# A change to a kernel

A Trainium2 kernel in raw Bass. Each change is traced through the code before it is run; then its result is given, and at the end why.

## The inputs

From the reference program:

~~~python
D_MODEL = 1024
BATCH = 1
SEQ = 4096
DEPTH = 1
DEC_BATCH = 1
DEC_SEQ = 2048
PAST_LEN = 128
HEAD_DIM = 64
N_ATTN_HEADS = 12
D_ATTN = N_ATTN_HEADS * HEAD_DIM
N_FOURIER_GROUPS = 4
FOURIER_GROUP = 64
D_FOURIER = N_FOURIER_GROUPS * FOURIER_GROUP
D_MIX = D_ATTN + D_FOURIER
D_IN_PROJ = 4 * D_ATTN + 2 * D_FOURIER
PATTERNS = ((128, 1), (512, 4), (2048, 16))
BLOCK = 64
N_BUCKETS = 32
MAX_DISTANCE = 1024
RMS_EPS = 1e-6
NEG = -1e30
kernel_name = "hybrid_dilated_attn_fnet_encoder"
_drawn_inputs = setup_inputs
def setup_inputs(seed: int = 0) -> dict:
    key = jax.random.key(seed)
    ks = jax.random.split(key, 10)
    f32 = jnp.float32
    x_prompt = jax.random.normal(ks[0], (BATCH, SEQ, D_MODEL), f32)
    x_sample = jax.random.normal(ks[1], (DEC_BATCH, DEC_SEQ, D_MODEL), f32)
    norm_g = 1.0 + 0.01 * jax.random.normal(ks[2], (DEPTH, D_MODEL), f32)
    w_in = jax.random.normal(ks[3], (DEPTH, D_MODEL, D_IN_PROJ), f32) * D_MODEL ** -0.5
    q_norm_g = 1.0 + 0.01 * jax.random.normal(ks[4], (DEPTH, HEAD_DIM), f32)
    k_norm_g = 1.0 + 0.01 * jax.random.normal(ks[5], (DEPTH, HEAD_DIM), f32)
    rel_bias = 0.1 * jax.random.normal(ks[6], (N_BUCKETS, N_ATTN_HEADS), f32)
    w_four = jax.random.normal(ks[7], (DEPTH, N_FOURIER_GROUPS, FOURIER_GROUP, FOURIER_GROUP), f32) * FOURIER_GROUP ** -0.5
    w_out = jax.random.normal(ks[8], (DEPTH, D_MIX, D_MODEL), f32) * D_MIX ** -0.5
    return {"x_prompt": x_prompt, "x_sample": x_sample, "norm_g": norm_g, "w_in": w_in,
            "q_norm_g": q_norm_g, "k_norm_g": k_norm_g, "rel_bias": rel_bias,
            "w_four": w_four, "w_out": w_out}
def setup_inputs(seed=0):
    import zlib
    import numpy as np
    out = dict(_drawn_inputs(seed))
    spreads = {}
    factors = {'norm_g': 8.0, 'q_norm_g': 8.0, 'k_norm_g': 8.0, 'rel_bias': 8.0}
    for name, (base, spread) in spreads.items():
        noise = np.random.default_rng([zlib.crc32(name.encode()), seed]).standard_normal(out[name].shape)
        drawn = base * np.exp(spread * noise) if base else spread * noise
        out[name] = __import__('jax').numpy.asarray(drawn.astype(out[name].dtype))
    for name, factor in factors.items():
        out[name] = (out[name] * factor).astype(out[name].dtype)
    return out
~~~

## The kernel

This version passes the check below. Parts that the changes do not touch are left out, as marked.

~~~python
import math
from contextlib import ExitStack
import numpy as np
import concourse.bass as bass
from concourse import mybir
from concourse.alu_op_type import AluOpType as ALU
F32 = mybir.dt.float32
F32R = mybir.dt.float32r
ACT = mybir.ActivationFunctionType
AX = mybir.AxisListType
P = 128
D = 1024
HD = 64
NH = 12
DA = NH * HD
NG = 4
DF = NG * HD
SEQS = (4096, 2048)
BASES = (0, 4096)
TOKENS = sum(SEQS)
TILES = TOKENS // P
KC = D // P
HALF = 2 * DA + DF
BANK = 512
BUCKETS = 32
# ... lines 26 to 28 left out
DILS = (1, 4, 16)
REACH = 64
LINE = 384
VW = HD + 1
VROW = (NH + 1) * VW
OROW = NH * VW + NH
PAIRS = NH // 2
N2 = 64
def t5_bucket(rel):
    half = BUCKETS // 2
# ... lines 39 to 44 left out
def constants():
    rel = np.arange(LINE) - (LINE // 2 - 1)
    onehot = np.zeros((BUCKETS + 1, len(DILS) * LINE), np.float32)
    for i, dil in enumerate(DILS):
        for j, r in enumerate(rel):
            row = t5_bucket(np.asarray(r * dil)) if abs(r) <= REACH else BUCKETS
# ... lines 51 to 65 left out
class Core:
    def __init__(self, nc, io):
        self.nc, self.io, self.keep = nc, io, ExitStack()
    def sb(self, stack, name, shape, dt=F32):
        return stack.enter_context(self.nc.sbuf_tensor(name, shape, dt))
    def ps(self, stack, name):
        return stack.enter_context(self.nc.psum_tensor(name, [P, BANK], F32))
    def sem(self, name):
        return self.keep.enter_context(self.nc.semaphore(name))
def build(nc, io):
    core = Core(nc, io)
    with core.keep:
        core.ident = core.sb(core.keep, "ident", [P, P])
        core.rstd_x = core.sb(core.keep, "rstd_x", [P, TILES])
        scratch = {"q": [TOKENS, DA], "k": [TOKENS, DA], "v": [TOKENS, VROW], "gate": [TOKENS, D],
                   "ab": [TOKENS, 2 * DF], "four": [TOKENS, DF], "line": [len(DILS), NH, P, LINE],
                   "o": [len(DILS), TOKENS, OROW],
                   "g_a": [2 * SEQS[0] // N2, N2 * DF], "g_b": [2 * SEQS[1] // N2, N2 * DF]}
        core.dram = {k: nc.dram_tensor("scratch_" + k, s, F32, kind="Internal").ap() for k, s in scratch.items()}
        with ExitStack() as tables:
            core.chan_w = core.sb(tables, "chan_w", [P, 2, 2 * P])
            setup(core)
            project(core, 0)
# ... lines 89 to 94 stand in the diff
    nc, io, dram = core.nc, core.io, core.dram
    loaded, cleared, mm_done, line_out, stored = (core.sem("setup_" + n) for n in
                                                  ("loaded", "cleared", "mm_done", "copied", "stored"))
    with ExitStack() as st:
        onehot = core.sb(st, "onehot", [BUCKETS + 1, len(DILS) * LINE])
        rel = core.sb(st, "rel", [BUCKETS + 1, NH])
        line = core.sb(st, "line", [NH, len(DILS) * LINE])
        chan = core.sb(st, "chan", [P, 2 * P])
        wf = core.sb(st, "wf", [P, 2, P])
        ps_line = [core.ps(st, f"ps_line{i}") for i in range(len(DILS))]
        ps_chan = [core.ps(st, f"ps_chan{i}") for i in range(2)]
        block = st.enter_context(nc.Block())
        n_loads = 4 + NG
        @block.gpsimd
        def _(pool):
            pool.memset(wf[:], 0.0).then_inc(cleared, 1)
            pool.memset(rel[:], 1.0).then_inc(cleared, 1)
        @block.sync
        def _(sp):
            sp.dma_start(core.ident[:], io["c_ident"]).then_inc(loaded, 16)
            sp.dma_start(onehot[:], io["c_onehot"]).then_inc(loaded, 16)
            sp.dma_start(chan[:], io["c_chan"]).then_inc(loaded, 16)
            sp.wait_ge(cleared, 2)
            sp.dma_start(rel[0:BUCKETS, :], io["rel_bias"]).then_inc(loaded, 16)
            for g in range(NG):
                lo = HD * (g % 2)
                sp.dma_start(wf[lo:lo + HD, g // 2, lo:lo + HD], io["w_four"][g]).then_inc(loaded, 16)
            sp.wait_ge(line_out, 1)
            for i in range(len(DILS)):
                sp.dma_start(dram["line"][i], line[:, i * LINE:(i + 1) * LINE].rearrange("h (a j) -> h a j", a=1)
                             .broadcast_to([NH, P, LINE])).then_inc(stored, 16)
            sp.wait_ge(stored, 16 * len(DILS))
# ... lines 127 to 137 left out
        def _(dve):
            dve.wait_ge(mm_done, len(DILS) + 2 * 2)
# ... lines 140 to 144 left out
def project(core, half):
    nc, io, dram = core.nc, core.io, core.dram
    name = lambda n: f"p{half}_{n}"
    S = lambda n: core.sem(name(n))
    w_in, w_hi_done, w_lo_done = [S("w_in0"), S("w_in1")], S("w_hi_done"), S("w_lo_done")
    gain_in, x_in, ones_done = S("gain_in"), [S("x_in0"), S("x_in1")], S("ones_done")
    sq_done, root_done, mean_done, h_done = S("sq_done"), S("root_done"), S("mean_done"), S("h_done")
    t_done, hi_done, lo_done = S("t_done"), S("hi_done"), S("lo_done")
# ... lines 153 to 157 left out
    stored = [S("stored0"), S("stored1")]
# ... lines 159 to 181 left out
    with ExitStack() as st:
        sb = lambda n, shape, dt=F32: core.sb(st, name(n), shape, dt)
        w_hi, w_lo = sb("w_hi", [P, KC, HALF], F32R), sb("w_lo", [P, KC, HALF], F32R)
        stage = [sb(f"stage{i}", [P, KC // 2, BANK]) for i in range(2)]
        gain = sb("gain", [P, KC])
# ... lines 187 to 190 left out
        if half == 0:
# ... lines 192 to 195 left out
            rows = [sb(f"qk{i}", [P, 2 * DA]) for i in range(2)]
            ab = [sb(f"ab{i}", [P, 2 * DF]) for i in range(2)]
            u, ut = sb("u", [P, DF]), sb("ut", [P, 2 * P])
        else:
            rows = [sb(f"v{i}", [P, VROW]) for i in range(2)]
            gate = [sb(f"gate{i}", [P, D]) for i in range(2)]
            expo, denom = sb("expo", [P, BANK]), sb("denom", [P, BANK])
        ps = [core.ps(st, name(f"ps{c}")) for c in range(4)]
        ps_t = [core.ps(st, name(f"ps_t{c}")) for c in range(4)]
# ... lines 205 to 211 left out
        def _(sp):
# ... lines 213 to 227 left out
            def step(t, s):
# ... lines 229 to 232 left out
                to = bass.ds(t * P, P)
# ... lines 234 to 244 left out
        def _(pe):
            def turn(t, s):
                pe.wait_ge(h_done, t + 1)
                if not early(t):
                    pe.wait_ge(lo_done, t * 2 - 2)
                for j in range(2):
                    for k in range(4):
                        ins = pe.transpose(ps_t[2 * s + j][:, k * P:(k + 1) * P],
                                           h[s][:, (4 * j + k) * P:(4 * j + k + 1) * P], core.ident[:])
                    ins.then_inc(t_done, 1)
            def product(t, s, c):
# ... lines 256 to 259 left out
                cols = slice(c * BANK, c * BANK + width[c])
                for k in range(KC):
                    for n, (a, b) in enumerate(((h_hi, w_hi), (h_hi, w_lo), (h_lo, w_hi))):
                        ins = pe.matmul(ps[c][:, 0:width[c]], a[s][:, k, :], b[:, k, cols],
                                        start=(k == 0 and n == 0), stop=(k == KC - 1 and n == 2))
                ins.then_inc(mm_done[c], 1)
            def turn_u(t):
                pe.wait_ge(u_done, t + 1)
                for j in range(2):
                    ins = pe.transpose(ps[3][:, DF + j * P:DF + (j + 1) * P], u[:, j * P:(j + 1) * P], core.ident[:])
# ... lines 270 to 340 left out
            def split_w(n):
                c, ks = units[n]
                act.wait_ge(w_in[n % 2], 16 * (n // 2 + 1))
                act.activation(w_hi[:, ks, c * BANK:c * BANK + width[c]], stage[n % 2][:, :, 0:width[c]],
                               ACT.Copy).then_inc(w_hi_done, 1)
# ... lines 346 to 357 left out
        def _(dve):
# ... lines 359 to 382 left out
            def split(t, s):
                for j in range(2):
                    dve.wait_ge(hi_done, t * 2 + j + 1)
                    for k in range(4):
                        kk = 4 * j + k
                        ins = dve.scalar_tensor_tensor(h_lo[s][:, kk, :], ps_t[2 * s + j][:, k * P:(k + 1) * P],
# ... lines 389 to 407 left out
            def silu(t, s, c, n):
                lo = 4 * HD if c == 1 else 0
                w = slice(lo, width[c])
                at = {3: DA, 1: 0, 2: 4 * HD}[c]
# ... lines 412 to 422 left out
            def step(t, s):
# ... lines 424 to 429 left out
                if half == 0:
                    for c in range(3):
# ... lines 432 to 435 left out
                        if c == 0:
                            dve.wait_ge(ut_done, t + 1)
                            dve.tensor_copy(ut[:], ps[3][:, DF:2 * DF]).then_inc(ut_copied, 1)
                        if c == 1:
                            dve.wait_ge(ab_done, t + 1)
                            dve.tensor_copy(ab[s][:], ps[3][:]).then_inc(out_done[3], 1)
# ... lines 442 to 446 left out
            def split_w(n):
                c, ks = units[n]
                cols = slice(c * BANK, c * BANK + width[c])
                dve.wait_ge(w_hi_done, n + 1)
                dve.tensor_tensor(w_lo[:, ks, cols], stage[n % 2][:, :, 0:width[c]], w_hi[:, ks, cols].bitcast(F32),
                                  ALU.subtract).then_inc(w_lo_done, 1)
# ... lines 453 to 458 left out
def fourier(core, name, seq, base):
    nc, io, dram = core.nc, core.io, core.dram
    S = lambda n: core.sem(f"four_{name}_{n}")
    n1 = seq // N2
    rows, quarter, pieces = 2 * n1, N2 * DF // 4, 4
    per_piece = quarter // BANK
    table_in, z_in, first_done, first_out = S("table_in"), [S(f"z_in{i}") for i in range(4)], S("first_done"), S("first_out")
    g_out, g_in = S("g_out"), [S(f"g_in{i}") for i in range(4)]
    second_done, second_out, stored = S("second_done"), S("second_out"), S("stored")
    with ExitStack() as st:
        sb = lambda n, shape: core.sb(st, f"four_{name}_{n}", shape)
# ... lines 470 to 473 left out
        ps = [core.ps(st, f"four_{name}_ps{i}") for i in range(8)]
# ... lines 475 to 478 left out
        groups = N2 * DF // BANK
        pairs = n1 // 2
        half_k = n1 // 2
        @block.sync
        def _(sp):
            sp.dma_start(first[:], io["c_first_" + name]).then_inc(table_in, 16)
            for i in range(pieces):
                for part in range(2):
                    sp.dma_start(z[part * n1:(part + 1) * n1, i * quarter:(i + 1) * quarter],
                                 tokens[part, :, i * N2 // 4:(i + 1) * N2 // 4, :]).then_inc(z_in[i], 16)
            sp.dma_start(second[:], io["c_second_" + name]).then_inc(table_in, 16)
# ... lines 490 to 494 left out
            for b in range(2):
                if b == 1:
                    sp.wait_ge(second_done, half_k // 2)
                for part in range(2):
                    sp.dma_start(g2[part * N2:(part + 1) * N2, :].rearrange("p (k c) -> p k c", c=DF),
                                 g_rows[part, :, b * half_k:(b + 1) * half_k, :]).then_inc(g_in[b], 16)
                sp.wait_ge(second_out, (b + 1) * half_k // 2)
                sp.dma_start(out[:, b * half_k:(b + 1) * half_k, :],
                             y.rearrange("p (k c) -> p k c", c=DF)[:, b * half_k:(b + 1) * half_k, :]).then_inc(stored, 16)
            sp.wait_ge(stored, 32)
        @block.tensor
        def _(pe):
            pe.wait_ge(table_in, 32)
# ... lines 508 to 514 left out
            pe.wait_ge(first_out, groups)
            for i in range(pairs):
# ... lines 517 to 520 left out
                for j in range(2):
                    k1 = 2 * i + j
                    kk = k1 % half_k
                    ins = pe.matmul(ps[i % 8][0:N2, j * DF:(j + 1) * DF], second[:, k1 * N2:(k1 + 1) * N2],
                                    g2[:, kk * DF:(kk + 1) * DF], start=True, stop=True)
                ins.then_inc(second_done, 1)
        @block.vector
        def _(dve):
            for i in range(groups):
                dve.wait_ge(first_done, i + 1)
                dve.tensor_copy(g[:, i * BANK:(i + 1) * BANK], ps[i % 8][0:rows, :]).then_inc(first_out, 1)
            for i in range(pairs):
                dve.wait_ge(second_done, i + 1)
                dve.tensor_copy(y[:, i * BANK:(i + 1) * BANK], ps[i % 8][0:N2, :]).then_inc(second_out, 1)
class Group:
    def __init__(self, dil, n, start, lo, hi):
# ... lines 537 to 542 stand in the diff
    lane = lambda i, d: i % d
    step = lambda i, d: i // d
    return [
        Group(1, 2, lambda i: i * a, *head),
        Group(1, 2, lambda i: i * b + (a - P), *tail),
        Group(1, a // P - 2, lambda i: i * P + P, *inner),
        Group(1, b // P - 2, lambda i: i * P + (a + P), *inner),
        Group(4, 4 * (a // P // 4 - 2), lambda i: step(i, 4) * (4 * P) + lane(i, 4) + 4 * P, *inner),
        Group(4, 4 * (b // P // 4 - 2), lambda i: step(i, 4) * (4 * P) + lane(i, 4) + (a + 4 * P), *inner),
        Group(4, 8, lambda i: step(i, 4) * a + lane(i, 4), *head),
        Group(4, 8, lambda i: step(i, 4) * b + lane(i, 4) + (a - 4 * P), *tail),
        Group(16, 16, lambda i: i, *head),
        Group(16, 16, lambda i: i + a // 2, *tail),
        Group(16, 16, lambda i: i + a, *alone),
    ]
# ... lines 558 to 580 stand in the diff
        ps_t, ps_p = core.ps(st, "att_ps_t"), core.ps(st, "att_ps_p")
        ps_s = [[core.ps(st, f"att_ps_s{i}{j}") for j in range(2)] for i in range(2)]
# ... lines 583 to 603 stand in the diff
        @block.sync
        def _(sp):
            sp.dma_start(gain_q[0:HD, :], io["q_norm_g"].rearrange("(p a) -> p a", a=1)).then_inc(table_in, 16)
# ... lines 607 to 775 stand in the diff
    mm_done, y_done, chain, stored = S("mm_done"), S("y_done"), S("chain"), [S("stored0"), S("stored1")]
    n_d = len(DILS)
    LOADS = n_d + 2
    LINKS = 11
    first = lambda t: isinstance(t, int) and t == 0
    early = lambda t: isinstance(t, int) and t < 2
    late = lambda t: isinstance(t, int) and t >= TILES - 2
    last = lambda t: isinstance(t, int) and t == TILES - 1
    def tiles(engine, step):
        step(0, 0)
        step(1, 1)
        with engine.Fori(1, TILES // 2 - 2) as it:
            step(it * 2, 0)
            step(it * 2 + 1, 1)
        for t in range(TILES - 4, TILES):
# ... lines 791 to 798 stand in the diff
        x = [sb(f"x{i}", [P, D]) for i in range(2)]
        least, shift, weight, part = (sb(n, [P, n_d, NH]) for n in ("least", "shift", "weight", "part"))
        total, inv = sb("total", [P, NH]), sb("inv", [P, NH])
        acc, term = sb("acc", [P, DA]), [sb(f"term{i}", [P, DA]) for i in range(2)]
        mix = [sb(f"mix{i}", [P, D]) for i in range(2)]
        m_hi = [sb(f"m_hi{i}", [P, KC, P], F32R) for i in range(2)]
        m_lo = [sb(f"m_lo{i}", [P, KC, P], F32R) for i in range(2)]
        y = [sb(f"y{i}", [P, D]) for i in range(2)]
        ps_t = [core.ps(st, f"out_ps_t{i}") for i in range(4)]
        ps_y = [core.ps(st, f"out_ps_y{i}") for i in range(4)]
        block = st.enter_context(nc.Block())
        @block.sync
        def _(sp):
            def load_rows(t, s):
                if not early(t):
                    sp.wait_ge(mix_done, t - 1)
                at = bass.ds(t * P, P)
                for i in range(n_d):
                    sp.dma_start(o[s][:, i, :], dram["o"][i, at, :]).then_inc(rows_in[s], 16)
                sp.dma_start(gate[s][:], dram["gate"][at, :]).then_inc(rows_in[s], 16)
                sp.dma_start(four[s][:], dram["four"][at, :]).then_inc(rows_in[s], 16)
# ... lines 820 to 829 stand in the diff
            load_rows(2, 0)
            def step(t, s):
                if not (isinstance(t, int) and t + 3 >= TILES):
                    load_rows(t + 3, 1 - s)
                sp.wait_ge(y_done, t * 2 + 2)
                sp.dma_start(io["y"][bass.ds(t * P, P), :], y[s][:]).then_inc(stored[s], 16)
                if not late(t):
                    load_x(t + 2, s)
            tiles(sp, step)
            for s in range(2):
                sp.wait_ge(stored[s], 16 * TILES // 2)
        @block.tensor
        def _(pe):
            def turn(t, s):
                pe.wait_ge(mix_done, t + 1)
                if not early(t):
                    pe.wait_ge(lo_done, t * 2 - 2)
                for j in range(2):
                    for k in range(4):
                        ins = pe.transpose(ps_t[2 * s + j][:, k * P:(k + 1) * P],
                                           mix[s][:, (4 * j + k) * P:(4 * j + k + 1) * P], core.ident[:])
                    ins.then_inc(t_done, 1)
            def step(t, s):
                pe.wait_ge(lo_done, t * 2 + 2)
                for c in range(2):
                    if not early(t):
                        pe.wait_ge(y_done, t * 2 + (c - 3))
                    for k in range(KC):
                        for n, (a, b) in enumerate(((m_hi, w_hi), (m_hi, w_lo), (m_lo, w_hi))):
                            ins = pe.matmul(ps_y[2 * s + c][:], a[s][:, k, :], b[:, k, c * BANK:(c + 1) * BANK],
                                            start=(k == 0 and n == 0), stop=(k == KC - 1 and n == 2))
                    ins.then_inc(mm_done, 1)
# ... lines 862 to 868 stand in the diff
            def weights(t):
                act.wait_ge(shift_done, t + 1)
                act.activation(weight[:], shift[:], ACT.Exp).then_inc(exp_done, 1)
            def first_term(t, s):
                act.wait_ge(share_done, t + 1)
                for h in range(NH):
                    ins = act.activation(acc[:, h * HD:(h + 1) * HD], o[s][:, 0, h * VW:h * VW + HD], ACT.Copy,
                                         scale=part[:, 0, h:h + 1])
                ins.then_inc(acc_done, 1)
            def split(t, s):
                for j in range(2):
                    act.wait_ge(t_done, t * 2 + j + 1)
                    if j == 0 and not early(t):
                        act.wait_ge(mm_done, t * 2 - 2)
                    ins = act.activation(m_hi[s][:, 4 * j:4 * j + 4, :],
                                         ps_t[2 * s + j][:].rearrange("p (k c) -> p k c", k=4), ACT.Copy)
                    ins.then_inc(hi_done, 1)
            def step(t, s):
                if not late(t):
                    weights(t + 2)
# ... lines 889 to 897 stand in the diff
            weights(1)
            first_term(1, 1)
# ... lines 900 to 909 stand in the diff
                def link(ins):
                    at[0] += 1
                    ins.then_inc(chain, 1)
                    dve.wait_ge(chain, links + at[0])
                dve.wait_ge(rows_in[s], (t - s) * (8 * LOADS) + 16 * LOADS)
                low = o[s][:, :, NH * VW:]
                heads = o[s][:, :, 0:NH * VW].rearrange("p i (h w) -> p i h w", w=VW)
                link(dve.tensor_tensor(least[:, 0, :], low[:, 0, :], low[:, 1, :], ALU.min))
                link(dve.tensor_tensor(least[:, 0, :], least[:, 0, :], low[:, 2, :], ALU.min))
                dve.tensor_tensor(shift[:], least[:, 0:1, :].broadcast_to([P, n_d, NH]), low,
                                  ALU.subtract).then_inc(shift_done, 1)
                dve.wait_ge(exp_done, t + 1)
                link(dve.tensor_tensor(part[:], weight[:], heads[:, :, :, HD], ALU.mult))
                link(dve.tensor_tensor(total[:], part[:, 0, :], part[:, 1, :], ALU.add))
                link(dve.tensor_tensor(total[:], total[:], part[:, 2, :], ALU.add))
                link(dve.reciprocal(inv[:], total[:]))
                dve.tensor_tensor(part[:], weight[:], inv[:].rearrange("p (a h) -> p a h", a=1).broadcast_to([P, n_d, NH]),
                                  ALU.mult).then_inc(share_done, 1)
                dve.wait_ge(share_done, t + 1)
                spread = lambda i: part[:, i, :].rearrange("p (h w) -> p h w", w=1).broadcast_to([P, NH, HD])
# ... lines 930 to 938 left out
                dve.tensor_tensor(mix[s][:, 0:DA], term[0][:], gate[s][:, 0:DA], ALU.mult).then_inc(mix_done, 1)
                assert at[0] == LINKS
            def split(t, s):
                for j in range(2):
                    dve.wait_ge(hi_done, t * 2 + j + 1)
                    dve.tensor_tensor(m_lo[s][:, 4 * j:4 * j + 4, :],
                                      ps_t[2 * s + j][:].rearrange("p (k c) -> p k c", k=4),
                                      m_hi[s][:, 4 * j:4 * j + 4, :].bitcast(F32), ALU.subtract).then_inc(lo_done, 1)
            def add_x(t, s, c):
                dve.wait_ge(mm_done, t * 2 + (c + 1))
                if c == 0:
                    if not early(t):
                        dve.wait_ge(stored[s], (t - s) * 8)
                    dve.wait_ge(x_in[s], (t - s) * 8 + 16)
                cols = slice(c * BANK, (c + 1) * BANK)
                dve.tensor_tensor(y[s][:, cols], ps_y[2 * s + c][:], x[s][:, cols], ALU.add).then_inc(y_done, 1)
# ... lines 955 to 965 left out
def kernel(x_prompt, x_sample, norm_g, w_in, q_norm_g, k_norm_g, rel_bias, w_four, w_out):
# ... lines 967 to 974 left out
    io = {k: nc.dram_tensor(k, a.shape, mybir.dt.from_np(a.dtype), kind="ExternalInput").ap()
          for k, a in arrays.items()}
    io["y"] = nc.dram_tensor("y", (TOKENS, D), F32, kind="ExternalOutput").ap()
# ... lines 978 to 980 left out
~~~

## The check

Each version is built for the chip and then run in the instruction-level simulator with its race detector on. The run must end, and the outputs must be finite and agree with the reference within bounds. A version can fail by a data race, a semaphore race, a deadlock, NaN or inf, wrong values, a read of memory that it has not written, or a refusal by the build. The simulator fills memory that was never written with NaN and refuses most reads of bytes that still belong to an earlier tile.

## Change 1, to the kernel above

~~~diff
--- before.py
+++ after.py
@@ -89,6 +89,7 @@
             project(core, 1)
         for name, seq, base in zip("ab", SEQS, BASES):
             fourier(core, name, seq, base)
+        core.w_out_hi, core.w_out_lo = (core.sb(core.keep, n, [P, KC, D], F32R) for n in ("w_out_hi", "w_out_lo"))
         attention(core)
         combine(core)
 def setup(core):
@@ -537,6 +538,18 @@
         self.dil, self.n, self.start, self.lo, self.w = dil, n, start, lo, hi - lo
         self.chunks = [min(P, self.w - at) for at in range(0, self.w, P)]
         self.loads = 1 + 2 * len(self.chunks)
+class Place:
+    def __init__(self, grp, i, s, base, before, following):
+        self.grp, self.i, self.s, self.base, self.before, self.following = grp, i, s, base, before, following
+        self.nr = i + base
+    def pair(self, p_):
+        return self.i * PAIRS + (self.base * PAIRS + p_)
+    def ahead(self, p_):
+        if p_ < PAIRS:
+            return self, p_
+        if not (isinstance(self.i, int) and self.i == self.grp.n - 1):
+            return Place(self.grp, self.i + 1, 1 - self.s, self.base, self.before, self.following), p_ - PAIRS
+        return self.following and (self.following, p_ - PAIRS)
 def tile_groups():
     a, b = SEQS
     inner, head, tail, alone = (0, 256), (64, 256), (0, 192), (64, 192)
@@ -558,23 +571,30 @@
 def attention(core):
     nc, io, dram = core.nc, core.io, core.dram
     S = lambda n: core.sem("att_" + n)
-    table_in, gain_done = S("table_in"), S("gain_done")
+    table_in, bias_in, gain_done, cleared = S("table_in"), [S(f"bias_in{i}") for i in range(3)], S("gain_done"), S("cleared")
+    w_in, w_hi_done, w_lo_done = S("w_in"), S("w_hi_done"), S("w_lo_done")
+    hi_done = S("hi_done")
     rows_in, stored = [S("rows_in0"), S("rows_in1")], [S("stored0"), S("stored1")]
     waited = S("waited")
     turned, qk_copied, scored, biased = S("turned"), S("qk_copied"), S("scored"), S("biased")
     exp_done, p_turned, p_copied, pv_done, o_copied = (S(n) for n in
                                                        ("exp_done", "p_turned", "p_copied", "pv_done", "o_copied"))
     with ExitStack() as st:
-        sb = lambda n, shape: core.sb(st, "att_" + n, shape)
+        sb = lambda n, shape, dt=F32: core.sb(st, "att_" + n, shape, dt)
         bias = sb("bias", [P, len(DILS), NH, 2 * P])
-        gain_q, gain_k = sb("gain_q", [P, 1]), sb("gain_k", [P, 1])
-        gain = sb("gain", [P, 2, P])
+        gain_q, gain_k, gain = sb("gain_q", [P, 1]), sb("gain_k", [P, 1]), sb("gain", [P, 1])
+        zeros = sb("zeros", [P, 2, P])
         q = [sb(f"q{i}", [P, DA]) for i in range(2)]
         k = [sb(f"k{i}", [P, 2, DA]) for i in range(2)]
         v = [sb(f"v{i}", [P, 2, VROW]) for i in range(2)]
         o = [sb(f"o{i}", [P, OROW]) for i in range(2)]
-        q_t = [sb(f"q_t{i}", [P, 2, P]) for i in range(2)]
-        k_t = [sb(f"k_t{i}", [P, 2 * P]) for i in range(2)]
+        stage = sb("stage", [P, KC, D])
+        q_hi = [sb(f"q_hi{i}", [P, 2, P], F32R) for i in range(2)]
+        q_lo = [sb(f"q_lo{i}", [P, 2, P], F32R) for i in range(2)]
+        k_hi = [sb(f"k_hi{i}", [P, 2 * P], F32R) for i in range(2)]
+        k_lo = [sb(f"k_lo{i}", [P, 2 * P], F32R) for i in range(2)]
+        q_all = [sb(f"q_all{i}", [P, 2, P]) for i in range(2)]
+        k_all = [sb(f"k_all{i}", [P, P]) for i in range(2)]
         s_b = [sb(f"s_b{i}", [P, 2, 2 * P]) for i in range(2)]
         p = [sb(f"p{i}", [P, 2, 2 * P]) for i in range(2)]
         p_t = [sb(f"p_t{i}", [P, 2, 2, P]) for i in range(2)]
@@ -583,21 +603,28 @@
         ps_o = [core.ps(st, f"att_ps_o{i}") for i in range(2)]
         block = st.enter_context(nc.Block())
         groups = tile_groups()
-        n_tables = len(DILS) + 4
-        def runs(engine, prologue, tile):
+        split_at = [n for n in range(1, 9)]
+        def runs(engine, prologue, tile, between=None):
             done, loads = 0, [0, 0]
+            starts = []
             for grp in groups:
+                starts.append((done, tuple(loads)))
+                done += grp.n
+                for s in range(2):
+                    loads[s] += 16 * grp.loads * (grp.n // 2)
+            prologue(Place(groups[0], 0, 0, 0, (0, 0), None))
+            for n, grp in enumerate(groups):
+                if between:
+                    between(n)
+                base, before = starts[n]
+                following = Place(groups[n + 1], 0, 0, *starts[n + 1], None) if n + 1 < len(groups) else None
                 half = grp.n // 2
-                prologue(grp, done, loads)
                 if half > 1:
                     with engine.Fori(0, half - 1) as it:
                         for s in range(2):
-                            tile(grp, done, it * 2 + s, s, tuple(loads), True, s == 0)
+                            tile(Place(grp, it * 2 + s, s, base, before, following), True)
                 for s in range(2):
-                    tile(grp, done, grp.n - 2 + s, s, tuple(loads), False, s == 0)
-                done += grp.n
-                for s in range(2):
-                    loads[s] += 16 * grp.loads * half
+                    tile(Place(grp, grp.n - 2 + s, s, base, before, following), False)
         def wait(engine, semaphore, count):
             if not isinstance(count, int) or count > 0:
                 engine.wait_ge(semaphore, count)
@@ -607,169 +634,211 @@
             sp.dma_start(gain_q[HD:P, :], io["q_norm_g"].rearrange("(p a) -> p a", a=1)).then_inc(table_in, 16)
             sp.dma_start(gain_k[0:HD, :], io["k_norm_g"].rearrange("(p a) -> p a", a=1)).then_inc(table_in, 16)
             sp.dma_start(gain_k[HD:P, :], io["k_norm_g"].rearrange("(p a) -> p a", a=1)).then_inc(table_in, 16)
-            for i in range(len(DILS)):
-                src = bass.AP(dram["line"].tensor, i * NH * P * LINE + LINE // 2 - 1 - REACH,
-                              [[LINE - 1, P], [P * LINE, NH], [1, 2 * P]])
-                sp.dma_start(bias[:, i, :, :], src).then_inc(table_in, 16)
-            def load(grp, done, i, s):
-                at = grp.start(i)
-                wait(sp, pv_done, i * PAIRS + PAIRS * (done - 1))
-                sp.dma_start(q[s][:], dram["q"][bass.ds(at, P, grp.dil), :]).then_inc(rows_in[s], 16)
+            def load(at, i, s):
+                grp, row = at.grp, at.grp.start(i)
+                wait(sp, pv_done, i * PAIRS + PAIRS * (at.base - 1))
+                sp.dma_start(q[s][:], dram["q"][bass.ds(row, P, grp.dil), :]).then_inc(rows_in[s], 16)
                 for j, n in enumerate(grp.chunks):
-                    key = at + (grp.lo - REACH + j * P) * grp.dil
+                    key = row + (grp.lo - REACH + j * P) * grp.dil
                     sp.dma_start(k[s][0:n, j, :], dram["k"][bass.ds(key, n, grp.dil), :]).then_inc(rows_in[s], 16)
                     sp.dma_start(v[s][0:n, j, :], dram["v"][bass.ds(key, n, grp.dil), :]).then_inc(rows_in[s], 16)
-            def prologue(grp, done, loads):
-                load(grp, done, 0, 0)
-                load(grp, done, 1, 1)
-            def tile(grp, done, i, s, loads, more, even):
-                at = grp.start(i)
+            def prologue(at):
+                load(at, 0, 0)
+                load(at, 1, 1)
+                for i in range(len(DILS)):
+                    src = bass.AP(dram["line"].tensor, i * NH * P * LINE + LINE // 2 - 1 - REACH,
+                                  [[LINE - 1, P], [P * LINE, NH], [1, 2 * P]])
+                    sp.dma_start(bias[:, i, :, :], src).then_inc(bias_in[i], 16)
+                for k_ in range(KC):
+                    sp.dma_start(stage[:, k_, :], io["w_out"][k_ * P:(k_ + 1) * P, :]).then_inc(w_in, 16)
+            def tile(at, more):
                 if more:
-                    load(grp, done, i + 2, s)
-                wait(sp, o_copied, i * 2 + 2 * (done + 1))
-                wait(sp, biased, i * NH + NH * (done + 1))
-                sp.dma_start(dram["o"][DILS.index(grp.dil), bass.ds(at, P, grp.dil), :], o[s][:]).then_inc(stored[s], 16)
+                    load(at, at.i + 2, at.s)
+                elif at.following:
+                    load(at.following, at.s, at.s)
+                wait(sp, o_copied, at.i * 2 + 2 * (at.base + 1))
+                wait(sp, biased, at.i * NH + NH * (at.base + 1))
+                sp.dma_start(dram["o"][DILS.index(at.grp.dil), bass.ds(at.grp.start(at.i), P, at.grp.dil), :],
+                             o[at.s][:]).then_inc(stored[at.s], 16)
             runs(sp, prologue, tile)
             for s in range(2):
                 sp.wait_ge(stored[s], 16 * len(DILS) * TILES // 2)
         @block.gpsimd
         def _(pool):
-            pool.memset(gain[:], 0.0).then_inc(gain_done, 1)
-            pool.wait_ge(gain_done, 1)
-            for e in range(2):
-                pool.memset(gain[HD * e:HD * (e + 1), e, :], 1.0 / math.sqrt(HD)).then_inc(gain_done, 1)
+            pool.memset(zeros[:], 0.0).then_inc(cleared, 1)
+            for i in range(2):
+                pool.memset(q_all[i][:], 0.0).then_inc(cleared, 1)
         @block.tensor
         def _(pe):
-            def turn(grp, i, s, g, p_, loads):
+            def turn(at, p_):
+                grp, s, g = at.grp, at.s, at.pair(p_)
                 if p_ == 0:
-                    pe.wait_ge(rows_in[s], (i - s) * (8 * grp.loads) + (16 * grp.loads + loads[s]))
+                    pe.wait_ge(rows_in[s], (at.i - s) * (8 * grp.loads) + (16 * grp.loads + at.before[s]))
                 wait(pe, qk_copied, g)
                 cols = slice(p_ * P, (p_ + 1) * P)
-                at = 0
+                to = 0
                 for j, n in enumerate(grp.chunks):
-                    pe.transpose(ps_t[:, at:at + n], k[s][0:n, j, cols], core.ident[0:n, 0:n])
-                    at += n
+                    pe.transpose(ps_t[:, to:to + n], k[s][0:n, j, cols], core.ident[0:n, 0:n])
+                    to += n
                 pe.transpose(ps_t[:, 2 * P:3 * P], q[s][:, cols], core.ident[:]).then_inc(turned, 1)
-            def score(grp, g, p_):
+            def score(at, p_):
+                w, g, b = at.grp.w, at.pair(p_), p_ % 2
                 pe.wait_ge(qk_copied, g + 1)
                 for e in range(2):
                     wait(pe, biased, g * 2 + (e - 3))
-                    pe.matmul(ps_s[p_ % 2][e][:, 0:grp.w], q_t[p_ % 2][:, e, :], k_t[p_ % 2][:, 0:grp.w],
-                              start=True, stop=True).then_inc(scored, 1)
-            def turn_p(grp, g, p_):
+                    to = ps_s[b][e][:, 0:w]
+                    if w == P:
+                        ins = pe.matmul(to, q_all[b][:, e, :], k_all[b][:], start=True, stop=True)
+                    else:
+                        for n, (x, y) in enumerate(((q_hi, k_hi), (q_hi, k_lo), (q_lo, k_hi))):
+                            ins = pe.matmul(to, x[b][:, e, :], y[b][:, 0:w], start=(n == 0), stop=(n == 2))
+                    ins.then_inc(scored, 1)
+            def turn_p(at, p_):
+                g = at.pair(p_)
                 wait(pe, p_copied, g)
                 for e in range(2):
                     pe.wait_ge(exp_done, g * 2 + (e + 1))
-                    for j, n in enumerate(grp.chunks):
+                    for j, n in enumerate(at.grp.chunks):
                         ins = pe.transpose(ps_p[0:n, (2 * e + j) * P:(2 * e + j + 1) * P],
                                            p[p_ % 2][:, e, j * P:j * P + n], core.ident[:])
                 ins.then_inc(p_turned, 1)
-            def weigh(grp, s, g, p_, tile_nr):
-                pe.wait_ge(p_copied, g + 1)
+            def weigh(at, p_):
+                chunks = at.grp.chunks
+                pe.wait_ge(p_copied, at.pair(p_) + 1)
                 b = p_ // 3
                 if p_ % 3 == 0:
-                    wait(pe, o_copied, tile_nr * 2 + (b - 1))
+                    wait(pe, o_copied, at.nr * 2 + (b - 1))
                 for e in range(2):
-                    at = (2 * p_ + e) * VW
-                    to = at - b * 6 * VW
-                    for j, n in enumerate(grp.chunks):
+                    col = (2 * p_ + e) * VW
+                    to = col - b * 6 * VW
+                    for j, n in enumerate(chunks):
                         ins = pe.matmul(ps_o[b][:, to:to + 2 * VW], p_t[p_ % 2][0:n, e, j, :],
-                                        v[s][0:n, j, at:at + 2 * VW], start=(j == 0), stop=(j == len(grp.chunks) - 1))
+                                        v[at.s][0:n, j, col:col + 2 * VW], start=(j == 0), stop=(j == len(chunks) - 1))
                 ins.then_inc(pv_done, 1)
-            def prologue(grp, done, loads):
-                g = done * PAIRS
-                turn(grp, 0, 0, g, 0, loads)
-                turn(grp, 0, 0, g + 1, 1, loads)
-                score(grp, g, 0)
-            def tile(grp, done, i, s, loads, more, even):
+            def prologue(at):
+                turn(at, 0)
+                turn(at, 1)
+                score(at, 0)
+            def tile(at, more):
                 for p_ in range(PAIRS):
-                    g = i * PAIRS + (done * PAIRS + p_)
-                    turn_p(grp, g, p_)
-                    if more or even or p_ + 1 < PAIRS:
-                        score(grp, g + 1, (p_ + 1) % PAIRS)
-                    if p_ + 2 < PAIRS:
-                        turn(grp, i, s, g + 2, p_ + 2, loads)
-                    elif more or even:
-                        turn(grp, i + 1, 1 - s, g + 2, p_ + 2 - PAIRS, loads)
-                    weigh(grp, s, g, p_, i + done)
+                    turn_p(at, p_)
+                    if at.ahead(p_ + 2):
+                        turn(*at.ahead(p_ + 2))
+                    if at.ahead(p_ + 1):
+                        score(*at.ahead(p_ + 1))
+                    weigh(at, p_)
             runs(pe, prologue, tile)
         @block.scalar
         def _(act):
-            def exponent(grp, i, s, g, p_):
+            def upper(at, p_):
+                w, g = at.grp.w, at.pair(p_)
+                act.wait_ge(turned, g + 1)
+                wait(act, scored, g * 2 - 2)
+                to = k_all[p_ % 2][:] if w == P else k_hi[p_ % 2][:, 0:w]
+                act.activation(to, ps_t[:, 0:w], ACT.Copy, scale=gain[:])
+                for e in range(2):
+                    rows = slice(HD * e, HD * (e + 1))
+                    ins = act.activation((q_all if w == P else q_hi)[p_ % 2][rows, e, :], ps_t[rows, 2 * P:3 * P], ACT.Copy)
+                ins.then_inc(qk_copied if w == P else hi_done, 1)
+            def exponent(at, p_):
                 for e in range(2):
                     head = NH * VW + 2 * p_ + e
-                    act.wait_ge(biased, g * 2 + (e + 1))
+                    act.wait_ge(biased, at.pair(p_) * 2 + (e + 1))
                     if e == 0:
-                        wait(act, p_turned, g - 1)
-                    act.activation(p[p_ % 2][:, e, 0:grp.w], s_b[p_ % 2][:, e, 0:grp.w], ACT.Exp,
-                                   bias=o[s][:, head:head + 1], scale=-1.0).then_inc(exp_done, 1)
-            def copy_p(grp, g, p_):
+                        wait(act, p_turned, at.pair(p_) - 1)
+                    act.activation(p[p_ % 2][:, e, 0:at.grp.w], s_b[p_ % 2][:, e, 0:at.grp.w], ACT.Exp,
+                                   bias=o[at.s][:, head:head + 1], scale=-1.0).then_inc(exp_done, 1)
+            def copy_p(at, p_):
+                g, chunks = at.pair(p_), at.grp.chunks
                 act.wait_ge(p_turned, g + 1)
                 wait(act, pv_done, g - 1)
                 src = ps_p[:].rearrange("p (e j q) -> p e j q", e=2, j=2)
-                if len(grp.chunks) == 2 and grp.chunks[1] == P:
+                if chunks == [P, P]:
                     act.activation(p_t[p_ % 2][:], src, ACT.Copy).then_inc(p_copied, 1)
                 else:
-                    for j, n in enumerate(grp.chunks):
+                    for j, n in enumerate(chunks):
                         ins = act.activation(p_t[p_ % 2][0:n, :, j, :], src[0:n, :, j, :], ACT.Copy)
                     ins.then_inc(p_copied, 1)
-            def tile(grp, done, i, s, loads, more, even):
+            def prologue(at):
+                act.wait_ge(gain_done, 1)
+                act.wait_ge(cleared, 7)
+                upper(at, 0)
+                upper(at, 1)
+                exponent(at, 0)
+            def tile(at, more):
                 for p_ in range(PAIRS):
-                    g = i * PAIRS + (done * PAIRS + p_)
-                    copy_p(grp, g, p_)
-                    if p_ + 1 < PAIRS:
-                        exponent(grp, i, s, g + 1, p_ + 1)
-                    elif more or even:
-                        exponent(grp, i + 1, 1 - s, g + 1, 0)
-            runs(act, lambda grp, done, loads: exponent(grp, 0, 0, done * PAIRS, 0), tile)
+                    copy_p(at, p_)
+                    if at.ahead(p_ + 2):
+                        upper(*at.ahead(p_ + 2))
+                    if at.ahead(p_ + 1):
+                        exponent(*at.ahead(p_ + 1))
+            def split_w(n):
+                if n in split_at:
+                    k_ = split_at.index(n)
+                    act.wait_ge(w_in, 16 * KC)
+                    act.activation(core.w_out_hi[:, k_, :], stage[:, k_, :], ACT.Copy).then_inc(w_hi_done, 1)
+            runs(act, prologue, tile, split_w)
         @block.vector
         def _(dve):
-            dve.wait_ge(table_in, 16 * n_tables)
-            dve.wait_ge(gain_done, 3)
-            dve.tensor_scalar(gain[:], gain[:], gain_q[:], gain_k[:], ALU.mult, ALU.mult).then_inc(gain_done, 1)
-            dve.wait_ge(gain_done, 4)
-            def copy_qk(grp, g, p_):
-                dve.wait_ge(turned, g + 1)
-                wait(dve, scored, g * 2 - 2)
-                dve.tensor_copy(k_t[p_ % 2][:, 0:grp.w], ps_t[:, 0:grp.w])
-                dve.tensor_tensor(q_t[p_ % 2][:], ps_t[:, 2 * P:3 * P].rearrange("p (e c) -> p e c", e=1)
-                                  .broadcast_to([P, 2, P]), gain[:], ALU.mult).then_inc(qk_copied, 1)
-            def add_bias(grp, i, s, g, p_, tile_nr):
-                if p_ == 0 and not (isinstance(tile_nr, int) and tile_nr < 2):
-                    dve.wait_ge(stored[s], (tile_nr - s) * 8)
+            dve.wait_ge(table_in, 16 * 4)
+            dve.tensor_scalar(gain[:], gain_q[:], gain_k[:], 1.0 / math.sqrt(HD), ALU.mult,
+                              ALU.mult).then_inc(gain_done, 1)
+            dve.wait_ge(gain_done, 1)
+            dve.wait_ge(cleared, 3)
+            for part in q_hi + q_lo:
+                dve.tensor_copy(part[:], zeros[:]).then_inc(cleared, 1)
+            dve.wait_ge(cleared, 7)
+            def lower(at, p_):
+                w, b = at.grp.w, p_ % 2
+                if w == P:
+                    return
+                dve.wait_ge(hi_done, at.pair(p_) + 1)
+                for e in range(2):
+                    rows = slice(HD * e, HD * (e + 1))
+                    dve.tensor_tensor(q_lo[b][rows, e, :], ps_t[rows, 2 * P:3 * P],
+                                      q_hi[b][rows, e, :].bitcast(F32), ALU.subtract)
+                dve.scalar_tensor_tensor(k_lo[b][:, 0:w], ps_t[:, 0:w], gain[:], k_hi[b][:, 0:w].bitcast(F32),
+                                         ALU.mult, ALU.subtract).then_inc(qk_copied, 1)
+            def add_bias(at, p_):
+                grp, s, b = at.grp, at.s, p_ % 2
+                if p_ == 0 and not (isinstance(at.nr, int) and at.nr < 2):
+                    dve.wait_ge(stored[s], (at.nr - s) * 8)
                 for e in range(2):
                     head = 2 * p_ + e
-                    dve.wait_ge(scored, g * 2 + (e + 1))
-                    wait(dve, exp_done, g * 2 + (e - 3))
+                    dve.wait_ge(scored, at.pair(p_) * 2 + (e + 1))
+                    wait(dve, exp_done, at.pair(p_) * 2 + (e - 3))
                     dve.sem_inc(waited, 1)
-                    dve.tensor_tensor_reduce(s_b[p_ % 2][:, e, 0:grp.w], ps_s[p_ % 2][e][:, 0:grp.w],
+                    dve.tensor_tensor_reduce(s_b[b][:, e, 0:grp.w], ps_s[b][e][:, 0:grp.w],
                                              bias[:, DILS.index(grp.dil), head, grp.lo:grp.lo + grp.w], -1.0, -3 * NEG,
                                              ALU.add, ALU.min, o[s][:, NH * VW + head:NH * VW + head + 1]).then_inc(biased, 1)
-            def copy_o(s, b, pairs):
-                dve.wait_ge(pv_done, pairs)
-                dve.tensor_copy(o[s][:, b * 6 * VW:(b + 1) * 6 * VW], ps_o[b][:, 0:6 * VW]).then_inc(o_copied, 1)
-            def prologue(grp, done, loads):
-                copy_qk(grp, done * PAIRS, 0)
-                copy_qk(grp, done * PAIRS + 1, 1)
-                add_bias(grp, 0, 0, done * PAIRS, 0, done)
-            def tile(grp, done, i, s, loads, more, even):
+            def copy_o(at, p_):
+                b = p_ // 3
+                dve.wait_ge(pv_done, at.pair(p_) + 1)
+                dve.tensor_copy(o[at.s][:, b * 6 * VW:(b + 1) * 6 * VW], ps_o[b][:, 0:6 * VW]).then_inc(o_copied, 1)
+            def prologue(at):
+                lower(at, 0)
+                lower(at, 1)
+                for i in range(len(DILS)):
+                    dve.wait_ge(bias_in[i], 16)
+                add_bias(at, 0)
+            def tile(at, more):
                 for p_ in range(PAIRS):
-                    g = i * PAIRS + (done * PAIRS + p_)
-                    if p_ + 1 < PAIRS:
-                        add_bias(grp, i, s, g + 1, p_ + 1, i + done)
-                    elif more or even:
-                        add_bias(grp, i + 1, 1 - s, g + 1, 0, i + (done + 1))
-                    if p_ + 2 < PAIRS:
-                        copy_qk(grp, g + 2, p_ + 2)
-                    elif more or even:
-                        copy_qk(grp, g + 2, p_ + 2 - PAIRS)
+                    if at.ahead(p_ + 1):
+                        add_bias(*at.ahead(p_ + 1))
+                    if at.ahead(p_ + 2):
+                        lower(*at.ahead(p_ + 2))
                     if p_ % 3 == 2:
-                        copy_o(s, p_ // 3, g + 1)
-            runs(dve, prologue, tile)
+                        copy_o(at, p_)
+            def split_w(n):
+                if n in split_at:
+                    k_ = split_at.index(n)
+                    dve.wait_ge(w_hi_done, k_ + 1)
+                    dve.tensor_tensor(core.w_out_lo[:, k_, :], stage[:, k_, :], core.w_out_hi[:, k_, :].bitcast(F32),
+                                      ALU.subtract).then_inc(w_lo_done, 1)
+            runs(dve, prologue, tile, split_w)
 def combine(core):
     nc, io, dram = core.nc, core.io, core.dram
     S = lambda n: core.sem("out_" + n)
-    w_in, w_hi_done, w_lo_done = [S("w_in0"), S("w_in1")], S("w_hi_done"), S("w_lo_done")
     rows_in, x_in, mix_done = [S("rows_in0"), S("rows_in1")], [S("x_in0"), S("x_in1")], S("mix_done")
     shift_done, exp_done, share_done, acc_done = S("shift_done"), S("exp_done"), S("share_done"), S("acc_done")
     t_done, hi_done, lo_done = S("t_done"), S("hi_done"), S("lo_done")
@@ -791,8 +860,7 @@
             step(t, t % 2)
     with ExitStack() as st:
         sb = lambda n, shape, dt=F32: core.sb(st, "out_" + n, shape, dt)
-        w_hi, w_lo = sb("w_hi", [P, KC, D], F32R), sb("w_lo", [P, KC, D], F32R)
-        stage = [sb(f"stage{i}", [P, D]) for i in range(2)]
+        w_hi, w_lo = core.w_out_hi, core.w_out_lo
         o = [sb(f"o{i}", [P, n_d, OROW]) for i in range(2)]
         gate = [sb(f"gate{i}", [P, D]) for i in range(2)]
         four = [sb(f"four{i}", [P, DF]) for i in range(2)]
@@ -820,10 +888,6 @@
             def load_x(t, s):
                 sp.dma_start(x[s][:], io["x"][bass.ds(t * P, P), :]).then_inc(x_in[s], 16)
             load_rows(0, 0)
-            for k in range(KC):
-                if k >= 2:
-                    sp.wait_ge(w_lo_done, k - 1)
-                sp.dma_start(stage[k % 2][:], io["w_out"][k * P:(k + 1) * P, :]).then_inc(w_in[k % 2], 16)
             load_rows(1, 1)
             load_x(0, 0)
             load_x(1, 1)
@@ -862,7 +926,6 @@
                     if c == 0 and not last(t):
                         turn(t + 1, 1 - s)
             turn(0, 0)
-            pe.wait_ge(w_lo_done, KC)
             tiles(pe, step)
         @block.scalar
         def _(act):
@@ -889,9 +952,6 @@
                     first_term(t + 2, s)
                 if not last(t):
                     split(t + 1, 1 - s)
-            for k in range(KC):
-                act.wait_ge(w_in[k % 2], 16 * (k // 2 + 1))
-                act.activation(w_hi[:, k, :], stage[k % 2][:], ACT.Copy).then_inc(w_hi_done, 1)
             weights(0)
             first_term(0, 0)
             split(0, 0)
@@ -900,10 +960,6 @@
             tiles(act, step)
         @block.vector
         def _(dve):
-            for k in range(KC):
-                dve.wait_ge(w_hi_done, k + 1)
-                dve.tensor_tensor(w_lo[:, k, :], stage[k % 2][:], w_hi[:, k, :].bitcast(F32),
-                                  ALU.subtract).then_inc(w_lo_done, 1)
             def mixed(t, s):
                 links = t * LINKS
                 at = [0]
~~~

### Trace

**Step 1, inventory in diff order.**
- build: `w_out_hi`, `w_out_lo` [P, 8, 1024] F32R enter `core.keep` before `attention`.
- `Place`: tile number, pair number, and `ahead`, which crosses into the next group.
- attention head: semaphores `bias_in[3]`, `cleared`, `hi_done`, `w_in`, `w_hi_done`, `w_lo_done`. Buffers `zeros`, `stage`, `q_hi/q_lo/k_hi/k_lo`, `q_all/k_all`, and `gain` shrunk to [P,1].
- `runs`: one prologue, `between(n)`, `following`.
- sync: loads cross groups; bias and `w_out` DMAs come after the first row loads.
- gpsimd: three memsets.
- tensor: turn now precedes score; products are split, with fp32 kept for w == 128.
- scalar: `upper` and `split_w` are added.
- vector: gain setup, zeroing, `lower`, `split_w`.
- combine: weight load and split removed, along with their waits.

**Step 2, space.** Bytes per partition in attention: weights 65536, stage 32768, bias 36864, zeros 1024, q 6144, k 12288, v 13520 (VROW 845), o 6336 (OROW 792), four hi/lo pairs 8192, q_all 2048, k_all 1024, s_b/p/p_t 12288, ident and rstd 704, gains 12. The sum is 198748, against about 212992 usable on trn2 as the Trainium skill's "SBUF — State Buffer" gives it. About 14 KB remain, and `chan_w` went with `tables`. PSUM: 1+1+4+2 = 8 banks.

**Step 3, group bookkeeping.** Group sizes are 2, 2, 30, 14, 24, 8, 8, 8, 16, 16, 16, which sum to 144 = 3·48. All are even, so s and tile parity agree across groups. In a Fori, the last i is n-3 and `ahead` gives n-2, s=0. Then i=n-2 is an int and gives n-1; i=n-1 gives `following` with i=0, s=0. A following Place has `following` None, but only `pair`, `nr` and `before` are used on it. The last group ends with None, which is falsy, so `if at.ahead(...)` skips.

**Step 4, row loads across groups.** `load` waits for pv_done ≥ 6(nr-1), which covers tile nr-2, the last user of slot s. At tile n-2, SP calls `load(at.following, 0, 0)` before storing n-2. Does that block? PE finishes n-2 using rows of n-1, already loaded, and stores no later than n-3, so no. At n-1, SP waits for PE's last `weigh`; before it PE runs `turn(following,0)` and `score(following,0)`. Those rows were requested at n-2. `add_bias(following,0)` waits for stored[0] ≥ 8·base, for example 16 at base 2: tile 0's store, issued before tile 1's load. No cycle. The rows_in target is 16·loads + before[s]; further increments on that slot need pv_done, after PE's wait, so they cannot satisfy it early.

**Step 5, pipeline order.** PE prologue: turn 0, turn 1 (qk_copied ≥ 1), score 0. Scalar: upper 0, upper 1, exponent 0. Vector: lower 0, lower 1, bias waits, add_bias 0. Tile 0, p 0: turn_p(0), turn(2) with qk_copied ≥ 2, score(1), weigh(0). Vector add_bias(1) needs scored(1), which needs only lower(1). Scalar copy_p(0), then upper(2) needs turned 3 and scored ≥ 2. Next trip: turn(3) needs lower(2), which follows add_bias(1); score(2) comes after it, and add_bias(2) follows lower(2). For a middle pair g, turn(g+2) needs lower(g+1), issued one trip earlier on Vector. At p=2, copy_o waits for weigh(2), whose p_copied comes from copy_p(2), before upper(4). No loop closes.

**Step 6, is `ps_t` ever hit by two engines at once?** ACT reads it in `upper`, which ends in hi_done; Vector starts `lower` after `hi_done ≥ g+1`; PE's turn(g+1) waits for qk_copied ≥ g+1. The accesses are serial. Only each engine's last instruction increments; "PSUM — Partial Sum Buffer" says ScalarE and VectorE queues are strict FIFO, and the increment is on an engine instruction. Both Vector instructions read one PSUM tensor and one SBUF tensor, which is legal.

**Step 7, operand reuse.** q_hi[b] was read by score(g-2); upper waits for scored ≥ 2g-2, exactly that pair's second increment. Vector writes q_lo[b], k_lo[b] with no scored wait of its own; hi_done from ACT carries it. ACT overwriting k_hi[b] against lower(g-2) reading it: turned g+1 implies PE waited for qk_copied g. ps_s reuse: biased ≥ 2g+e-3 is pair g-2, head e. Each `start=(n == 0)` opens a group in its own bank, so has_written bits of another group are not cleared.

**Step 8, qk_copied has two incrementing engines.** Only `alone` has w == 128, and it is last. ACT increments for pair g after turned g+1, and that turn waited for all g earlier increments, the final Vector one included. hi_done is never needed there, so its numbering has no gap. No semaphore ambiguity.

**Step 9, zeros and gain.** Pool raises `cleared` to 3. Vector waits for 3 before adding its own four, so only Pool can satisfy it. ACT and Vector then wait for 7. Off-diagonal halves of q_hi, q_lo come from `zeros`, of q_all from Pool, and `upper` writes only `rows` of half e. PE gets all of them through qk_copied. gain = gq·gk/8 sits on head-dimension partitions; moving it from q to k leaves the dot product alone. ACT waits for gain_done. table_in is four DMAs, 64.

**Step 10, output buffers.** add_bias at p 0 waits for stored at nr ≥ 2. The low columns of o[s] were read by exponents that precede pv_done and hence the stored tile. `store` needs both o_copied 2(nr+1) and biased 12(nr+1). p, p_t, ps_p, ps_o all use global pair or tile counts, so crossing groups keeps each reuse distance.

**Step 11, weight split.** w_in is awaited at 128, all eight slices. `between(n)` runs for n = 1..8, giving k_ 0..7 on both engines. Vector at a boundary waits for ACT, whose remaining work there (`upper(following,1)`, `exponent(following,0)`) needs lower and add_bias that Vector issued before its last copy_o. No cycle. Combine's `pe.wait_ge(w_lo_done, KC)` is gone; the writer is now in a previous Block. The Trainium skill does not say what Block exit does; likely it orders the two Blocks. No name of the removed semaphores remains in the printed combine lines.

**Step 12, precision.** Is hi·hi + hi·lo + lo·hi enough with gains of 8? Logits sum terms of a few hundred in total size; the dropped lo·lo is near 2^-22 relative, about 1e-4 in a logit. The projections use the same three products. k_lo subtracts k_hi from ps_t·gain in fp32, the value ACT rounded. F32R operands are all written through F32R views.

**Step 13, weighing.** No fault was followed to failure. The riskiest new access is Vector writing q_lo/k_lo without its own `scored` wait, closed by `act ... wait(act, scored, g * 2 - 2)` plus `dve.wait_ge(hi_done, at.pair(p_) + 1)`. Residual doubt lies in float32r tolerance and register pressure. The forecast is that the kernel passes.

Verdict before the run: it passes the check (chance of passing: 83 in 100).

### Result

The version passed the check.

## Why change 1 passed

A near version was refused by the build:

~~~text
AssertionError: memset: ap has dtype dt.float32r, which MEMSET cannot write (the compiler back end fails NEFF generation with NCC_IXCG864, an ISA check); memset a float32 bitcast of the access pattern instead, ap.bitcast(dt.float32), which fills it with the constant's float32 bits (a float32r matmul truncates the low 12 mantissa bits of whatever the tile holds)
  line 1044, in kernel: build(nc, io)
  line 93, in build: attention(core)
  line 668, in attention: @block.gpsimd
  line 675, in _: pool.memset(q_lo[i][:], 0.0).then_inc(cleared, 1)
~~~

From that version to this one (the hunks that bear on the fault; 9 others are left out):

~~~diff
--- before.py
+++ after.py
@@ -584,5 +584,5 @@
         bias = sb("bias", [P, len(DILS), NH, 2 * P])
         gain_q, gain_k, gain = sb("gain_q", [P, 1]), sb("gain_k", [P, 1]), sb("gain", [P, 1])
-        own = sb("own", [P, 2, P])
+        zeros = sb("zeros", [P, 2, P])
         q = [sb(f"q{i}", [P, DA]) for i in range(2)]
         k = [sb(f"k{i}", [P, 2, DA]) for i in range(2)]
@@ -668,10 +666,7 @@
         @block.gpsimd
         def _(pool):
-            pool.memset(own[:], 0.0).then_inc(cleared, 1)
-            pool.wait_ge(cleared, 1)
-            for e in range(2):
-                pool.memset(own[HD * e:HD * (e + 1), e, :], 1.0).then_inc(cleared, 1)
+            pool.memset(zeros[:], 0.0).then_inc(cleared, 1)
             for i in range(2):
-                pool.memset(q_lo[i][:], 0.0).then_inc(cleared, 1)
+                pool.memset(q_all[i][:], 0.0).then_inc(cleared, 1)
         @block.tensor
         def _(pe):
@@ -741,6 +736,9 @@
                 wait(act, scored, g * 2 - 2)
                 to = k_all[p_ % 2][:] if w == P else k_hi[p_ % 2][:, 0:w]
-                act.activation(to, ps_t[p_ % 2][:, 0:w], ACT.Copy,
-                               scale=gain[:]).then_inc(hi_done, 1)
+                act.activation(to, ps_t[:, 0:w], ACT.Copy, scale=gain[:])
+                for e in range(2):
+                    rows = slice(HD * e, HD * (e + 1))
+                    ins = act.activation((q_all if w == P else q_hi)[p_ % 2][rows, e, :], ps_t[rows, 2 * P:3 * P], ACT.Copy)
+                ins.then_inc(qk_copied if w == P else hi_done, 1)
             def exponent(at, p_):
                 for e in range(2):
@@ -764,4 +762,5 @@
             def prologue(at):
                 act.wait_ge(gain_done, 1)
+                act.wait_ge(cleared, 7)
                 upper(at, 0)
                 upper(at, 1)
@@ -786,24 +785,18 @@
                               ALU.mult).then_inc(gain_done, 1)
             dve.wait_ge(gain_done, 1)
-            dve.wait_ge(cleared, clears)
-            def upper(at, p_):
-                g = at.pair(p_)
-                dve.wait_ge(turned, g + 1)
-                wait(dve, scored, g * 2 - 2)
-                to = q_all if at.grp.w == P else q_hi
-                dve.tensor_tensor(to[p_ % 2][:], ps_t[p_ % 2][:, 2 * P:3 * P].rearrange("p (e c) -> p e c", e=1)
-                                  .broadcast_to([P, 2, P]), own[:], ALU.mult).then_inc(q_hi_done, 1)
+            dve.wait_ge(cleared, 3)
+            for part in q_hi + q_lo:
+                dve.tensor_copy(part[:], zeros[:]).then_inc(cleared, 1)
+            dve.wait_ge(cleared, 7)
             def lower(at, p_):
-                w, b, g = at.grp.w, p_ % 2, at.pair(p_)
-                dve.wait_ge(hi_done, g + 1)
-                dve.wait_ge(q_hi_done, g + 1)
+                w, b = at.grp.w, p_ % 2
                 if w == P:
-                    dve.sem_inc(qk_copied, 1)
                     return
+                dve.wait_ge(hi_done, at.pair(p_) + 1)
                 for e in range(2):
                     rows = slice(HD * e, HD * (e + 1))
-                    dve.tensor_tensor(q_lo[b][rows, e, :], ps_t[b][rows, 2 * P:3 * P],
+                    dve.tensor_tensor(q_lo[b][rows, e, :], ps_t[rows, 2 * P:3 * P],
                                       q_hi[b][rows, e, :].bitcast(F32), ALU.subtract)
-                dve.scalar_tensor_tensor(k_lo[b][:, 0:w], ps_t[b][:, 0:w], gain[:], k_hi[b][:, 0:w].bitcast(F32),
+                dve.scalar_tensor_tensor(k_lo[b][:, 0:w], ps_t[:, 0:w], gain[:], k_hi[b][:, 0:w].bitcast(F32),
                                          ALU.mult, ALU.subtract).then_inc(qk_copied, 1)
             def add_bias(at, p_):
~~~

The easiest place to break is the zero fill of the halves that `upper` and `lower` never write: both touch only `rows` of head `e`, while each matmul reads all 128 partitions of `q_hi[b][:, e, :]` and `q_lo[b][:, e, :]`. Those tiles are F32R.

The near version filled one pair directly with `pool.memset(q_lo[i][:], 0.0)`. The build stopped there: "ap has dtype dt.float32r, which MEMSET cannot write". That rule comes from the message.

This version lets Pool fill only F32 tiles, `zeros` and `q_all`. Vector then fills the F32R ones with `dve.tensor_copy(part[:], zeros[:])` for `part in q_hi + q_lo`. In the near version `q_hi` needed no fill, because a multiply by `own` wrote both halves; here `upper` writes rows only, so `q_hi` is in the loop too.

The order is also closed: Vector waits for `cleared` 3 before copying, and ACT and Vector wait for 3 + 4 = 7 before `upper` and `lower`. PE reads after `qk_copied`. The near diff also changed PSUM tiles and semaphores; the refusal tests none of that.

On a chip. No chip run of this version is shown, and a pass in the simulator leaves that open.

The trace in hindsight. The forecast was right. Step 9 decided most: it found a writer for every off-diagonal half and the counts 3 and 7. Step 12 noted that F32R operands are written through F32R views. Neither asked whether Pool's fill is legal for its dtype, which is where the near version broke; step 13 named another access as riskiest.

Step 5 is false in "scored(1), which needs only lower(1)": on PE, `score` of pair 1 also stands behind `turn_p` of pair 0, which waits for `exp_done` 2, and `turn` of pair 2. All of these can finish, so no cycle follows. Step 3 is too narrow in "only `pair`, `nr` and `before` are used on it": `load`, `turn`, `upper` and `add_bias` also read `grp`, `i` or `s` of a following Place. All of these are set, and `ahead` is not called on it, so its conclusion stands.

Step 12's logit error was an estimate, and step 11's Block ordering an inference. The pass settles the tolerance and build doubts for this check.

To carry over. When a change makes matmul operands float32r and writes them only in part, check who fills the rest and that the filling instruction may write that dtype: the build refuses a float32r memset, while a Vector copy from a zeroed float32 tile passed here.
